# A change to a kernel

A Trainium2 kernel in Tile. Each change is traced through the code before it is run; then its result is given, and at the end why.

## The inputs

From the reference program:

~~~python
D_MODEL = 1024
BATCH = 1
SEQ = 1024
DEPTH = 1
DEC_BATCH = 8
DEC_SEQ = 4
PAST_LEN = 512
PAGE_SIZE = 128
HEAD_DIM = 64
ATT_GROUPS = ((128, 1), (512, 4), (2048, 16))
HEADS_PER_GROUP = 4
N_ATT_HEADS = HEADS_PER_GROUP * len(ATT_GROUPS)
ATT_WIDTH = N_ATT_HEADS * HEAD_DIM
SSM_HEAD_DIM = 64
SSM_WIDTH = D_MODEL
SSM_HEADS = SSM_WIDTH // SSM_HEAD_DIM
SSM_STATE = 128
SSM_GROUPS = 2
SSM_HPG = SSM_HEADS // SSM_GROUPS
SSM_CONV = 4
SSM_CHUNK = 128
XBC_WIDTH = SSM_WIDTH + 2 * SSM_GROUPS * SSM_STATE
MIX_WIDTH = ATT_WIDTH + SSM_WIDTH
IN_SPLITS = (ATT_WIDTH, 2 * ATT_WIDTH, 3 * ATT_WIDTH, 3 * ATT_WIDTH + SSM_WIDTH, 3 * ATT_WIDTH + SSM_WIDTH + XBC_WIDTH)
IN_WIDTH = IN_SPLITS[-1] + SSM_HEADS
D_FF = 128 * int(math.ceil(8 * D_MODEL / 3 / 128))
FFN_CONV = 3
EPS = 1e-6
kernel_name = 'hymba_ssd_dilated_convffn_step'
~~~

The reference program's inputs, by name, type and shape:

~~~text
x_prompt: float32 [1, 1024, 1024]
x_sample: float32 [8, 4, 1024]
cache_kv0: float32 [1, 8, 128, 2, 4, 64]
cache_kv1: float32 [1, 8, 512, 2, 4, 64]
cache_kv2: float32 [1, 8, 512, 2, 4, 64]
state_ssm: float32 [1, 8, 16, 64, 128]
state_conv: float32 [1, 8, 3, 1536]
state_ffn_conv: float32 [1, 8, 2, 5632]
norm_mix: float32 [1, 1024]
w_in: float32 [1, 1024, 4880]
q_norm: float32 [1, 64]
k_norm: float32 [1, 64]
conv_w: float32 [1, 4, 1536]
conv_b: float32 [1, 1536]
dt_bias: float32 [1, 16]
a_log: float32 [1, 16]
d_skip: float32 [1, 16]
ssm_norm: float32 [1, 1024]
w_out: float32 [1, 1792, 1024]
norm_ffn: float32 [1, 1024]
w_up: float32 [1, 1024, 5632]
ffn_conv_w: float32 [1, 3, 5632]
ffn_conv_b: float32 [1, 5632]
w_down: float32 [1, 2816, 1024]
~~~

## The kernel

This version passes the check below. Parts that the changes do not touch are left out, as marked.

~~~python
import random
from collections import deque
from contextlib import ExitStack
from functools import partial
import numpy as np
import concourse.bass as bass
import concourse.tile as tile
from concourse import mybir
F32 = mybir.dt.float32
F32R = mybir.dt.float32r
AF = mybir.ActivationFunctionType
ALU = mybir.AluOpType
AX = mybir.AxisListType
PSUM = bass.MemoryType.PSUM
DRAM = bass.MemoryType.DRAM
D = 1024
S = 1024
NB = 8
NS = 32
NT = S + NS
HD = 64
# ... lines 22 to 29 left out
CH = 352
K8 = 8
WIN = 4880
QN = 256 + 16
# ... lines 34 to 85 left out
OUTS = [
    ("y_prompt", (1, S, D)),
    ("y_sample", (NB, 4, D)),
    ("kv0p", (1, 1, 128, 2, 4, HD)),
    ("kv1p", (1, 1, 512, 2, 4, HD)),
    ("kv2p", (1, 1, S, 2, 4, HD)),
# ... lines 92 to 94 left out
    ("kv0s", (1, NB, 4, 2, 4, HD)),
    ("kv1s", (1, NB, 4, 2, 4, HD)),
    ("kv2s", (1, NB, 4, 2, 4, HD)),
# ... lines 98 to 103 left out
def raw_ap(base, offset, dims):
    return bass.AP(tensor=base.tensor, offset=base.offset + offset, ap=dims)
RAW = (F32, F32R)
BUFFERS = {
    "ident": ([128, 128], F32, 1, 0, 9), "ones": ([128, 128], F32, 1, 0, 9), "neghalf": ([128, 24], F32, 1, 0, 9),
    "rb": ([128, NT], F32, 1, 2, 9), "rtok": ([128, 9], F32, 1, 0, 9), "ss": ([128, 9], F32, 1, 0, 9),
    "rr": ([128, 9], F32, 1, 6, 9), "cw": ([128, 260], F32, 1, 0, 9),
    "triu": ([128, 128], F32, 1, 0, 6), "par": ([16, 128], F32, 1, 0, 2), "pk": ([128, 256], F32, 1, 0, 7),
    "dt": ([128, 9, 16], F32, 1, 0, 7), "acum": ([128, 8, 16], F32, 1, 0, 6), "dend": ([128, 8, 16], F32, 1, 0, 6),
    "cdec": ([128, 8, 16], F32, 1, 0, 6), "acs": ([32, 16], F32, 1, 0, 7), "dtw": ([96, 16], F32, 1, 0, 7),
    "e128": ([128, 16], F32, 1, 0, 7), "cdecs": ([128, 8, 8], F32, 1, 0, 7), "dsk": ([128, 8], F32, 1, 0, 7),
    "dsk2": ([128, 16], F32, 1, 0, 1), "rT": ([9, 128], F32, 1, 0, 9),
# ... lines 116 to 133 stand in the diff
    "smt": ([16, 136], F32, 1, 2, 3), "ats": ([128, 6, NS], F32, 1, 2, 3),
    "dt_x": ([128, 9, 16], F32, 1, 1, 1), "dt_e": ([128, 9, 16], F32, 1, 1, 1), "dt_s": ([128, 9, 16], F32, 1, 1, 1),
    "dt_q": ([128, 9, 16], F32, 1, 1, 1), "dt_p": ([128, 9, 16], F32, 1, 1, 1), "na": ([128, 16], F32, 1, 1, 1),
    "acT": ([16, 128], F32, 1, 1, 1), "acTT": ([16, 512], F32, 2, 1, 1),
    "wl": ([128, D], RAW, 3, 2, 9), "wh": ([128, D], F32R, 2, 2, 9),
    "XS": ([128, K8, NT], RAW, 1, 3, 8), "zsm": ([128, K8, NS], F32, 1, 5, 7), "ssq": ([128, NT], F32, 1, 5, 9),
    "BC": ([128, 4, S], F32, 1, 3, 5), "BCs": ([128, 4, NS], F32, 1, 3, 7), "xss": ([128, K8, NS], F32, 1, 3, 7), "stc": ([128, 12, 24], F32, 1, 2, 4), "ncv": ([128, 12, 27], F32, 1, 3, 5),
# ... lines 141 to 150 left out
    "yh": ([128, K8, NT], F32R, 1, 7, 8), "yacc": ([128, K8, NT], F32, 1, 7, 9),
    "A0h": ([128, NT], F32R, 3, 6, 7), "A0l": ([128, NT], RAW, 3, 6, 7),
    "A1h": ([128, NT], F32R, 3, 7, 7), "A1l": ([128, NT], RAW, 3, 6, 7),
    "sqs": ([128, 8, 32], F32, 1, 7, 7),
    "x2h": ([128, K8, NT], F32R, 1, 8, 9), "x2l": ([128, K8, NT], F32R, 1, 8, 9),
    "sq2": ([128, NT], F32, 1, 8, 8), "tt": ([128, CH], F32, 2, 8, 8),
    "gp": ([128, K8, NT], F32R, 1, 9, 9), "stf": ([128, 44, 16], F32, 1, 8, 9), "st_in2": ([16, 512], F32, 1, 8, 8),
    "dl": ([128, D], RAW, 4, 9, 9), "dh": ([128, D], F32R, 4, 9, 9), "fci": ([128, 1080], F32, 2, 9, 9),
    "facc": ([128, 1080], F32, 3, 9, 9), "nf": ([128, 18], F32, 8, 9, 9), "tst": ([18, 512], F32, 1, 9, 9),
}
class Memory:
    def __init__(self, nc, base, end):
# ... lines 163 to 176 stand in the diff
            for i in range(n):
                views = [nc.alloc_sbuf_tensor_at(f"{name}_{i}_{v}", shape, d, offset=at[name, i]).ap()
                         for v, d in enumerate(dt if isinstance(dt, tuple) else (dt,))]
                ring.append(tuple(views) if isinstance(dt, tuple) else views[0])
            self.rings[name] = [ring, 0]
    @staticmethod
    def place(items, base, end):
        placed, where = [], {}
        for n, (size, name, i, t0, t1) in enumerate(items):
            at = base
            for lo, hi in sorted((o, o + z) for o, z, a, b in placed if not (b < t0 or a > t1)):
                if at + size <= lo:
                    break
                at = max(at, hi)
            if at + size > end:
                return None, n
            placed.append((at, size, t0, t1))
            where[name, i] = at
        return where, None
# ... lines 196 to 205 left out
class Side:
# ... lines 207 to 209 left out
    def add(self, name, gens, width=2, gap=1):
        ent = self.q.setdefault(name, [[], [], width, gap, 0])
        ent[0] += list(gens)
    def step(self, ent, g):
        try:
            if next(g):
                self.early.append((ent, g))
        except StopIteration:
            ent[1].remove(g)
    def pre(self):
        todo, self.early = self.early, []
        for ent, g in todo:
            self.step(ent, g)
    def tick(self):
        waits = [g for _, g in self.early]
        for ent in list(self.q.values()):
            waiting, active, width, gap, left = ent
            ent[4] = max(left - 1, 0)
            if len(active) < width and waiting and not ent[4]:
                active.append(waiting.pop(0))
                ent[4] = gap
            for g in list(active):
                if not any(g is w for w in waits):
                    self.step(ent, g)
        self.q = {n: e for n, e in self.q.items() if e[0] or e[1]}
    def drain(self, names=None):
        while set(self.q) & set(names or self.q):
            self.pre()
            self.tick()
def body(tc, A):
    nc = tc.nc
    V, AC, G, T, SP = nc.vector, nc.scalar, nc.gpsimd, nc.tensor, nc.sync
# ... lines 242 to 244 left out
    def close_all():
        for st in reversed(opened):
            st.close()
        ctx.close()
    def pool(name, side="left", space=None, **kw):
        st = ExitStack()
# ... lines 251 to 255 left out
        else:
            a["side"] = side
            a["reuse_waits"] = "tile"
        a.update(kw)
        p = st.enter_context(tc.tile_pool(**a))
        opened.append(st)
        return p, st
    R = Memory(nc, (nc.sbuf_base + 127) // 128 * 128, nc.sbuf_top // 128 * 128)
    dr, dr_st = pool("dr", space=DRAM)
    qscr = [dr.tile([S, 3, 256], F32, name=f"qscr{g}") for g in range(3)]
    qs = [[dr.tile([NS, 256], F32, name=f"qs{g}{w}") for w in range(3)] for g in range(3)]
    kcat = dr.tile([NB, 144, 2, 256], F32, name="kcat")
    oscr = [dr.tile([128, 1024], F32, name=f"oscr{g}") for g in range(3)]
    rscr = dr.tile([NT], F32, name="rscr")
    ryscr = dr.tile([NT], F32, name="ryscr")
# ... lines 271 to 276 stand in the diff
    acsscr = dr.tile([16, NS], F32, name="acsscr")
    ident = R("ident")
    SP.dma_start(ident, A["ident"])
    ones = R("ones")
    G.memset(ones, 1.0)
    neghalf = R("neghalf")
    G.memset(neghalf, -0.5)
    rb = R("rb")
    rtok = R("rtok")
    ss = R("ss")
    G.memset(ss, 1.0)
# ... lines 288 to 305 left out
    xsp = R("xsp")
    dtr = R("dtr")
    G.memset(dtr, 0.0)
    pk = R("pk")
    X = [R("xh"), R("xl")]
# ... lines 311 to 315 left out
    def p_st():
        return pp.tile([128, 512], F32, name="p_st", tag="st", bufs=3)
    side = Side()
    done = set()
    def rsqrt_mean(dst, src, n, cols):
        G.tensor_scalar(dst, src, 1.0 / n, EPS, op0=ALU.mult, op1=ALU.add)
        G.tensor_tensor(dst, dst, neghalf[: dst.shape[0], :cols], op=ALU.pow)
    def r_store(r, scr):
        ps = p_st()
        T.transpose(ps[:9, :128], r, ident)
        rT = R("rT")
# ... lines 327 to 353 stand in the diff
        xt = R("xt")
        src = A["x_prompt"][0, i * 128:(i + 1) * 128, :] if i < 8 else A["x_sample"].rearrange("b t d -> (b t) d")
        SP.dma_start(xt[:rows], src)
        xts[i] = xt
    saves = []
    def x_save():
        while saves:
            SP.dma_start(*saves.pop(0))
    def x_tile(i):
        rows = 128 if i < 8 else NS
        x_save()
        xt = xts.pop(i)
        c0 = i * 128
        jk = R("jk")
        AC.activation(jk[:rows], xt[:rows], AF.Square, accum_out=ss[:rows, i:i + 1])
        rsqrt_mean(rtok[:, i:i + 1], ss[:, i:i + 1], D, 1)
        for kk in range(2):
            ps = p_st()
            for j in range(4):
                T.transpose(ps[:, j * 128:j * 128 + rows], xt[:rows, (kk * 4 + j) * 128:(kk * 4 + j + 1) * 128],
                            ident[:rows, :rows])
            pv = ps.rearrange("p (j c) -> p j c", j=4)[:, :, :rows]
            ks = slice(kk * 4, kk * 4 + 4)
            sx = R("sx")[:, :, :rows]
            V.tensor_tensor(sx, pv, g_in[:, ks, None].to_broadcast([128, 4, rows]), op=ALU.mult)
            xr = R("xr")[:, :, :rows]
            (V.tensor_copy if kk else AC.copy)(xr, pv)
            saves.append((xscr[:, ks, c0:c0 + rows], xr))
            h = X[0][:, ks, c0:c0 + rows]
            AC.copy(h, sx)
            G.tensor_tensor(X[1][:, ks, c0:c0 + rows], sx, f32(h), op=ALU.subtract)
        if i == 8:
            for p in range(2):
                V.tensor_copy(xsp[:, :, p, :], X[p][:, :, S:NT])
# ... lines 388 to 391 left out
        ps = p_st()
        T.transpose(ps[:, :8], st_g, ident[:8, :8])
        V.tensor_copy(g_in, ps[:, :8])
    def cols_load():
# ... lines 396 to 402 left out
        st = R("cst_in")
        G.memset(st[:8, 0, :], 0.0)
        def put(b, r, ap, n):
            SP.dma_start(st[r:r + n, b, :], ap)
# ... lines 407 to 416 left out
        for _ in range(4):
            yield
        ps = p_st()
        c = 0
        for b, n in ((0, 84), (1, 128), (2, 48)):
            T.transpose(ps[:, c:c + n], st[:n, b, :], ident[:n, :n])
# ... lines 423 to 425 left out
    def states_in(sp, dst, nm, rows, per, nf):
        src = A[nm].rearrange("o b i c -> (o b i) c")
        for f0 in range(0, nf, per):
            st = R(sp)[:rows, :per * 128]
            SP.dma_start(st, src[:, f0 * 128:(f0 + per) * 128])
            yield
            ps = p_st()
            for f in range(per):
                T.transpose(ps[:, f * rows:(f + 1) * rows], st[:, f * 128:(f + 1) * 128], ident[:rows, :rows])
            yield True
            AC.copy(dst[:, f0:f0 + per, :], ps[:, :per * rows].rearrange("p (f r) -> p f r", f=per))
            yield
# ... lines 438 to 444 stand in the diff
    for w, nm in enumerate(("q_norm", "k_norm")):
# ... lines 446 to 508 stand in the diff
            d, s = stores.pop(0)
# ... lines 510 to 515 stand in the diff
        SP.dma_start(b[:, :, :n], A[f"bias{g}"])
        bias_t[g] = b
    def att_gen(g, i, at):
        qt = R("qt" + at)
        full = qscr[g].rearrange("t w c -> t (w c)")
        if g == 0:
            SP.dma_start(qt, full[i * 128:(i + 1) * 128, :])
            first = i == 0
        elif g == 1:
            r, blk = divmod(i, 2)
            SP.dma_start(qt, full[blk * 512 + r:(blk + 1) * 512:4, :])
            first = blk == 0
        else:
            for e in range(2):
                SP.dma_start(qt[e * 64:(e + 1) * 64], full[2 * i + e:S:16, :])
            first = True
# ... lines 532 to 534 left out
        ps = p_st()
# ... lines 536 to 539 left out
        qT = R("qT" + at)
# ... lines 541 to 544 left out
        nk = 128 if first else 256
        sps = p_sa()
        for h in range(4):
# ... lines 548 to 551 left out
            if not first:
# ... lines 553 to 557 left out
        P = R("P" + at)
        st = R("stt")
        off = 256 - nk if g < 2 else 0
        for h in range(4):
            hb = (h % 2) * 512 + (h // 2) * nk
            V.tensor_tensor_reduce(out=P[:, h * nk:(h + 1) * nk], in0=sps[:, hb:hb + nk],
                                   in1=bias_t[g][:, h, off:off + nk], scale=1.0, scalar=-3e38,
                                   op0=ALU.add, op1=ALU.max, accum_out=st[:, 8 + h:9 + h])
        V.tensor_scalar(st[:, 0:4], st[:, 8:12], -1.0, None, op0=ALU.mult)
        yield
        for h in range(4):
            AC.activation(P[:, h * nk:(h + 1) * nk], P[:, h * nk:(h + 1) * nk], AF.Exp, bias=st[:, h:h + 1],
                          accum_out=st[:, 4 + h:5 + h])
# ... lines 571 to 573 left out
        for b in range(nb):
# ... lines 575 to 578 left out
            pts.append(ps)
        yield True
        PT = R("PT" + at)
# ... lines 582 to 587 left out
        ps = p_st()
        for j in range(2):
            for b in range(nb):
                vt = qt if b == nb - 1 else pq
                for e in range(2):
                    h = 2 * j + e
                    T.matmul(ps[e * 64:(e + 1) * 64, j * 128:(j + 1) * 128],
                             lhsT=vt[:, 512 + h * 64:512 + (h + 1) * 64],
                             rhs=PT[:, b * 512 + h * 128:b * 512 + (h + 1) * 128],
# ... lines 597 to 603 stand in the diff
            SP.dma_start(rows[i * 128:(i + 1) * 128, :], st[:, :8])
        elif g == 1:
            AC.copy(au[:, :, blk * 512 + r:(blk + 1) * 512:4], pv)
            SP.dma_start(rows[blk * 512 + r:(blk + 1) * 512:4, :], st[:, :8])
        else:
            for e in range(2):
# ... lines 610 to 615 stand in the diff
    ml = {}
    def per_b(src):
        return raw_ap(src, 0, [[1024, NB], [0, 16], [1, 1024]])
    def samp_gen(g):
        U = U_S[g]
        q = R("sq_q")
        SP.dma_start(q, per_b(qs[g][0]))
# ... lines 623 to 625 left out
        o = R("so")
        m = R(f"ml{g}")
        ml[g] = m
        def load(w, c):
            kt = R("kt")
            if g == 0:
                SP.dma_start(kt[:, :768], raw_ap(kcat, w * 256 + c * 3 * 512, [[9 * 512, 128], [512, 3], [1, 256]]))
            elif c == U - 1:
                SP.dma_start(kt, per_b(qs[g][1 + w]))
            else:
                SP.dma_start(kt, raw_ap(A[f"cache_kv{g}"], w * 256 + c * DIL[g] * 512,
                                        [[32 * 512, 128], [512, 4], [1, 256]]))
            return kt
        order = [(w, c) for w in range(2) for c in range(3 if g == 0 else U)]
        queue = list(order)
        tiles = {}
        def ahead(n):
            while queue and len(tiles) < n:
# ... lines 644 to 646 left out
                tiles[queue.pop(0)] = load(w, c)
        ahead(1)
        yield
        for w, c in order:
# ... lines 651 to 653 left out
            kt = tiles.pop((w, c))
            ahead(1)
            if w == 1 and c == 0:
                V.tensor_tensor(sc[:, :U * 16], sc[:, :U * 16], bl[:, :U * 16], op=ALU.add)
                sv = sc[:, :U * 16].rearrange("p (u e) -> p e u", e=16)
                V.tensor_reduce(m[:, 0:16], sv, op=ALU.max, axis=AX.X, negate=True)
                V.tensor_tensor(sv, sv, m[:, 0:16, None].to_broadcast([128, 16, U]), op=ALU.add)
                AC.activation(sc[:, :U * 16], sc[:, :U * 16], AF.Exp)
                V.tensor_reduce(m[:, 16:32], sv, op=ALU.add, axis=AX.X)
                yield
            if g == 0:
                for t in range(4):
                    pr = R("pr")
                    pv = pr.rearrange("p (u h d) -> p u h d", u=3, h=4)
                    kv = kt[:, :768].rearrange("p (u h d) -> p u h d", u=3, h=4)
                    s3 = sc[:, c * 48:(c + 1) * 48].rearrange("p (u t h) -> p u t h", u=3, t=4)[:, :, t, :]
                    if w == 0:
                        G.tensor_tensor(pr.rearrange("p (u e) -> p u e", u=3),
                                        kt[:, :768].rearrange("p (u e) -> p u e", u=3),
                                        q[:, None, t * 256:(t + 1) * 256].to_broadcast([128, 3, 256]), op=ALU.mult)
                        yield
                        V.tensor_reduce(s3, pv, op=ALU.add, axis=AX.X)
                    else:
                        G.tensor_tensor(pv, kv, s3[:, :, :, None].to_broadcast([128, 3, 4, 64]), op=ALU.mult)
# ... lines 678 to 686 left out
            elif w == 0:
                G.tensor_tensor(kt, kt, q, op=ALU.mult)
                yield
                V.tensor_reduce(sc[:, c * 16:(c + 1) * 16], kt.rearrange("p (e d) -> p e d", d=64), op=ALU.add,
                                axis=AX.X)
            else:
                pb = sc[:, c * 16:(c + 1) * 16, None].to_broadcast([128, 16, 64])
                dst = o if c == 0 else kt
                G.tensor_tensor(dst.rearrange("p (e d) -> p e d", d=64), kt.rearrange("p (e d) -> p e d", d=64), pb,
                                op=ALU.mult)
                yield
                if c:
                    V.tensor_tensor(o, o, kt, op=ALU.add)
# ... lines 700 to 703 left out
    def samp_comb():
# ... lines 705 to 714 left out
        ps = p_st()
# ... lines 716 to 718 left out
        V.tensor_reduce(mt[:, 0:8], ps[:16, :128].rearrange("p (b c) -> p b c", b=8), op=ALU.min, axis=AX.X)
        V.tensor_copy(mt[:, 8:136].rearrange("p (b c) -> p b c", b=8), mt[:, 0:8, None].to_broadcast([16, 8, 16]))
        yield
        ps = p_st()
# ... lines 723 to 731 left out
        V.tensor_reduce(nm[:, 0:16], nm[:, 80:128].rearrange("p (g e) -> p e g", g=3), op=ALU.add, axis=AX.X)
        yield
        ps = p_st()
# ... lines 735 to 738 left out
        V.tensor_tensor(wv, wv, nm[:, None, 16:32].to_broadcast([128, 3, 16]), op=ALU.mult)
        yield
        ps = p_st()
        for g in range(3):
            o = R("so")
            SP.dma_start(o, oscr[g])
            yield
            V.tensor_tensor(o.rearrange("p (e d) -> p e d", d=64), o.rearrange("p (e d) -> p e d", d=64),
                            nm[:, 32 + g * 16:48 + g * 16, None].to_broadcast([128, 16, 64]), op=ALU.mult)
            yield
            for j in range(2):
                for t in range(4):
                    c = (2 * g + j) * NS + t * 8
# ... lines 752 to 756 left out
        SP.dma_start(attscr[:, :, S:NT].rearrange("c p n -> p c n"), ats)
        yield
    def comb_gen():
# ... lines 760 to 781 left out
        for q in range(2):
            pf.append(p_st())
            for i in range(4):
                T.transpose(pf[q][:12, i * 128:(i + 1) * 128], e[:, q * 4 + i].rearrange("p g h -> p (g h)"), ident)
        yield True
        for q in range(2):
# ... lines 788 to 795 stand in the diff
        f_load(1)
        f_load(2)
# ... lines 798 to 808 stand in the diff
    def dt_gen():
        def tmp(name):
            return R(name)
        x, e, s, q, p = (tmp(f"dt_{n}") for n in "xesqp")
        SP.dma_start(q[:, 0, :], raw_ap(A["dt_bias"], 0, [[0, 128], [1, 16]]))
        SP.dma_start(q[:, 1, :], raw_ap(A["a_log"], 0, [[0, 128], [1, 16]]))
        V.tensor_tensor(x, dtr, q[:, None, 0, :].to_broadcast([128, 9, 16]), op=ALU.add)
# ... lines 816 to 819 left out
        AC.activation(e, e, AF.Exp, scale=-1.0)
        yield
        V.tensor_scalar(s, e, 2.0, None, op0=ALU.add)
        V.reciprocal(s, s)
        yield
        V.tensor_tensor(s, s, e, op=ALU.mult)
        V.tensor_tensor(q, s, s, op=ALU.mult)
# ... lines 827 to 830 left out
        V.scalar_tensor_tensor(p, p, 1.0, s, op0=ALU.add, op1=ALU.mult)
        V.tensor_scalar(x, x, 0.0, None, op0=ALU.max)
        V.scalar_tensor_tensor(dt, p, 2.0, x, op0=ALU.mult, op1=ALU.add)
        V.scalar_tensor_tensor(e, dt, -1.0, na[:, None, :].to_broadcast([128, 9, 16]), op0=ALU.mult, op1=ALU.mult)
# ... lines 835 to 837 left out
        ps = p_st()
# ... lines 839 to 869 left out
        ps = p_st()
# ... lines 871 to 874 left out
        SP.dma_start(acsscr, at_[:, 0:NS])
        V.tensor_tensor(at_[:, 64:128].rearrange("p (c b) -> p c b", c=8),
                        at_[:, None, 32:64:4].to_broadcast([16, 8, 8]),
                        pk[:16, 234:242, None].to_broadcast([16, 8, 8]), op=ALU.mult)
        yield
        yield
        ps = p_st()
# ... lines 882 to 887 left out
    def w_load(n):
        if n >= len(wseq):
            return
        src, nk = wseq[n]
        raw, lo = R("wl")
        SP.dma_start(raw[:, :nk * 128].rearrange("p (k c) -> p k c", k=nk), src.rearrange("(k p) c -> p k c", p=128))
        wt[n] = [None, lo, raw]
    def w_split(n, part, low):
        if n >= len(wseq):
            return
        _, nk = wseq[n]
# ... lines 899 to 901 left out
        hi, lo, raw = w
        c = slice(part * nk // 2 * 128, (part + 1) * nk // 2 * 128)
        if low:
            V.tensor_tensor(lo[:, c], raw[:, c], f32(hi[:, c]), op=ALU.subtract)
        else:
            AC.copy(hi[:, c], raw[:, c])
    def fm_unit(ps, hl, moving, c0, k0, k1):
        hi, lo, _ = hl
        for k in range(k0, k1):
            mh, ml_ = moving[k]
            c = slice(k * 128, (k + 1) * 128)
            T.matmul(ps[:, :CH], lhsT=hi[:, c], rhs=mh[:, c0:c0 + CH], start=k == 0, stop=False)
            T.matmul(ps[:, :CH], lhsT=hi[:, c], rhs=ml_[:, c0:c0 + CH], start=False, stop=False)
            T.matmul(ps[:, :CH], lhsT=lo[:, c], rhs=mh[:, c0:c0 + CH], start=False, stop=k == len(moving) - 1)
# ... lines 916 to 920 left out
    def chunk(n, moving, evac, psum=p_mm, after=None, more=None, steps=(0, 2, 2, 2), hold=None, first=0):
        held = []
        pss = []
        for j in range(3 if first else 0):
            pss.append(psum())
            fm_unit(pss[j], wt[n], moving, j * CH, 0, first)
        for j in range(3):
            if j == 0:
                w_load(n + 2)
            ps = pss[j] if first else psum()
            fm_unit(ps, wt[n], moving, j * CH, first, len(moving))
            side.pre()
            if j == 0:
                run_post(steps[0])
            held.append(partial(evac, j, ps))
# ... lines 936 to 940 left out
            if hold is None or hold in done:
                while held:
                    held.pop(0)()
# ... lines 944 to 946 left out
            side.tick()
# ... lines 948 to 951 left out
        del wt[n]
    XCH = [8, 10, 0, 1, 2, 3, 9, 11, 4, 5, 6, 7]
    win = A["w_in"][0]
    for f in XCH:
        wseq.append((win[:, 3328 + f * 128:3328 + (f + 1) * 128], 8))
    for f in range(8):
        wseq.append((win[:, 2304 + f * 128:2304 + (f + 1) * 128], 8))
    for m in range(8):
        wseq.append((A["w_out"][0, 0:768, m * 128:(m + 1) * 128], 6))
    for m in range(8):
        wseq.append((A["w_out"][0, 768:1792, m * 128:(m + 1) * 128], 8))
    PART = 2
    NP = 22 // PART
    for f in range(22):
        for u in range(2):
# ... lines 967 to 972 stand in the diff
        else:
            bias_load(2, "2")
            side.add("att", att_chain(2, "2"), 4, 2)
        side.add("kvout", [kv_out(g)], 1)
    def kv_out(g):
        keep = (128, 512, S)[g]
        dst = A[f"kv{g}p"].rearrange("a b s w h d -> (a b s) w (h d)")
        for r in range(0, keep, 128):
            for _ in range(3):
                yield
            SP.dma_start(dst[r:r + 128], qscr[g][S - keep + r:S - keep + r + 128, 1:3, :])
    def samp_rows(g, w):
        SP.dma_start(A[f"kv{g}s"].rearrange("a b t w h d -> (a b t) w (h d)")[:, w - 1, :], qs[g][w])
        if g == 0:
            ck = A["cache_kv0"].rearrange("a b r w h d -> (a b) r w (h d)")[:, :, w - 1]
            SP.dma_start(kcat[:, 0:128, w - 1], ck)
            SP.dma_start(kcat[:, 132:144, w - 1], ck[:, 0:12])
            SP.dma_start(kcat[:, 128:132, w - 1], qs[0][w].rearrange("(b t) c -> b t c", b=NB))
# ... lines 991 to 1001 stand in the diff
                if n + 2 < 9:
                    x_tile(ORDER[n + 2])
# ... lines 1004 to 1015 stand in the diff
                if n in (1, 3):
                    w_load(n // 2)
                if n in (5, 6):
                    w_split(0, n - 5, False)
# ... lines 1020 to 1034 stand in the diff
    XS, YL = R("XS")
    zsm = R("zsm")
    ssq = R("ssq")
    BC = R("BC")
    xss, BCs = R("xss"), R("BCs")
    SP.dma_start(rb, raw_ap(rscr, 0, [[0, 128], [1, NT]]))
    ncv = R("ncv")
    group_end(2)
    Xm = [(X[0][:, k], X[1][:, k]) for k in range(K8)]
    SEG = 7
    def xbc_chunk(n, f):
        ci = R(f"ci{n % 2}")
        smp = ci[:, 1027:1083].rearrange("p (b s) -> p b s", s=SEG)
        def evac(j, ps):
            c0 = j * CH
            if j == 0:
                G.memset(ci[:, 0:3], 0.0)
                G.tensor_copy(smp[:, :, 0:3], stc[:, f, :].rearrange("p (b s) -> p b s", s=3))
            w = min(CH, S - c0)
            V.tensor_tensor(ci[:, 3 + c0:3 + c0 + w], ps[:, :w], rb[:, c0:c0 + w], op=ALU.mult)
            if j == 2:
                V.tensor_tensor(smp[:, :, 3:7], ps[:, w:w + NS].rearrange("p (b t) -> p b t", t=4),
                                rb[:, S:NT].rearrange("p (b t) -> p b t", t=4), op=ALU.mult)
        def after():
            acc = R("acc")
            L = 1080
            def first():
                AC.activation(acc[:, :L], ci[:, 0:L], AF.Identity, scale=cw_x[:, 0, f:f + 1], bias=cb_x[:, f:f + 1])
                G.tensor_copy(ncv[:, f, :].rearrange("p (j s) -> p j s", s=3),
# ... lines 1064 to 1067 left out
            def last():
                dst, smp = (XS[:, f], xss[:, f]) if f < 8 else (BC[:, f - 8], BCs[:, f - 8])
                AC.activation(dst[:, :S], acc[:, :S], AF.Silu)
# ... lines 1071 to 1073 left out
            before = list(post) or [int, int]
            post.clear()
            return [before[0], first, before[1]] + [partial(tap, i) for i in (1, 2, 3)] + [last]
        chunk(n, Xm, evac, after=after, steps=(1, 1, 2, 1))
# ... lines 1078 to 1080 left out
    def ab_load():
        if ab_order:
            g, c = ab_order.pop(0)
# ... lines 1084 to 1086 left out
    def ssd_gen(g, c):
# ... lines 1088 to 1099 left out
        V.tensor_tensor(xdt.rearrange("p (h d) -> p h d", h=8), ps1.rearrange("p (h d) -> p h d", h=8),
                        dt[:, c, g * 8:g * 8 + 8, None].to_broadcast([128, 8, 64]), op=ALU.mult)
# ... lines 1102 to 1105 left out
        Ab = decays.pop((g, c))
# ... lines 1107 to 1114 left out
        G.tensor_tensor(xdw.rearrange("p (h d) -> p h d", h=8), xdt.rearrange("p (h d) -> p h d", h=8),
                        dend[:, c, g * 8:g * 8 + 8, None].to_broadcast([128, 8, 64]), op=ALU.mult)
        yield
        V.tensor_tensor(M, M, cbm[:, None, :128].to_broadcast([128, 8, 128]), op=ALU.mult)
        G.tensor_tensor(Ab, Ab, Ct[:, None, :].to_broadcast([128, 8, 128]), op=ALU.mult)
        yield
        hp = hst.get(g)
        ps = p_sa()
# ... lines 1123 to 1133 left out
        T.matmul(pss, lhsT=cbm[:, 128:256], rhs=xdw, start=True, stop=True)
        hn = R("hn")
        if hp is not None:
            G.tensor_tensor(hn.rearrange("p (h d) -> p h d", h=8), hp.rearrange("p (h d) -> p h d", h=8),
                            cdec[:, c, g * 8:g * 8 + 8, None].to_broadcast([128, 8, 64]), op=ALU.mult)
# ... lines 1139 to 1164 left out
    def ssd_go(g):
        side.add("ssd", [ssd_gen(g, c) for c in range(8)], 5, 2)
        if g:
            side.q["ssd"][3] = 1
        yield
    def comb_go():
        while "att" in side.q and (side.q["att"][0] or side.q["att"][1]):
# ... lines 1172 to 1174 left out
    side.add("comb", [comb_go()], 1)
    for g in range(2):
        need = {("x", f) for f in ((8, 10, 0, 1, 2, 3), (9, 11, 4, 5, 6, 7))[g]}
        side.add(f"ssd_go{g}", [when(need | {"att"}, partial(ssd_go, g))], 1)
    for n, f in enumerate(XCH):
# ... lines 1180 to 1194 left out
    side.add("conv_out", [when({"att", ("x", 7)}, conv_out)], 1)
    def samp_ssd():
# ... lines 1197 to 1199 left out
        SP.dma_start(Ab, raw_ap(acsscr, 0, [[0, 32], [NS, 16], [1, NS]]))
        h8 = lambda ap: ap.rearrange("p (h d) -> p h d", d=64)
        x3 = R("hT")[:, :, :96]
        V.tensor_copy(x3.rearrange("p f (r n) -> p f r n", r=3), xss[:, :, None, :].to_broadcast([128, 8, 3, NS]))
        b3 = R("b3")
        V.tensor_copy(b3.rearrange("p g (r n) -> p g r n", r=3), BCs[:, 0:2, None, :].to_broadcast([128, 2, 3, NS]))
        yield
        px = []
        for g in range(2):
# ... lines 1209 to 1211 left out
            px.append(ps)
# ... lines 1213 to 1219 left out
        for g in range(2):
            hs = slice(g * 8, g * 8 + 8)
            c = slice(g * 512, (g + 1) * 512)
            V.tensor_tensor(h8(xdt[:, c]), h8(px[g][:32]), dt[:32, 8, hs, None].to_broadcast([32, 8, 64]), op=ALU.mult)
            V.tensor_tensor(h8(xw[:, c]), h8(px[g][:96]), dtw[:, hs, None].to_broadcast([96, 8, 64]), op=ALU.mult)
        cbm = R("scbm")
        V.tensor_tensor(cbm, pb[:32, 0:64].rearrange("p (g i) -> p g i", g=2),
                        pk[:32, None, 0:32].to_broadcast([32, 2, 32]), op=ALU.mult)
# ... lines 1228 to 1236 left out
        V.tensor_tensor(M, Ab, acs[:, :, None].to_broadcast([32, 16, 32]), op=ALU.subtract)
        V.tensor_scalar(M, M, 0.0, None, op0=ALU.min)
# ... lines 1239 to 1243 left out
        for g in range(2):
            V.tensor_tensor(M[:, g * 8:g * 8 + 8], M[:, g * 8:g * 8 + 8],
                            cbm[:, None, g, :].to_broadcast([32, 8, 32]), op=ALU.mult)
        ys = R("ys")
        V.tensor_tensor(ys, xss, dsk[:, :, None].to_broadcast([128, 8, NS]), op=ALU.mult)
# ... lines 1249 to 1265 left out
        def state(c):
            g = c // 4
            st = sts.pop(c)
            if c % 4 == 0:
                Bms[g] = R("Bm")
                V.tensor_tensor(Bms[g], f32(Bt[:, g, None, :]).to_broadcast([96, 8, 128]),
                                pk[:96, 226:234, None].to_broadcast([96, 8, 128]), op=ALU.mult)
            pt = []
            for q in range(2):
                pt.append(p_st())
                for j in range(4):
                    T.transpose(pt[q][:, j * 128:(j + 1) * 128], st[:, q * 4 + j, :], ident)
# ... lines 1278 to 1281 left out
            G.tensor_tensor(st, st, cdecs[:, c, :, None].to_broadcast([128, 8, 128]), op=ALU.mult)
# ... lines 1283 to 1290 left out
            for q in range(2):
                pn.append(p_st())
# ... lines 1293 to 1296 left out
            V.tensor_tensor(mk.rearrange("p q (e d) -> p q e d", e=2),
                            ps[:, :256].rearrange("p (q e d) -> p q e d", q=2, e=2),
                            em[:, :, 2 * c:2 * c + 2, None].to_broadcast([128, 2, 2, 64]), op=ALU.mult)
            for q in range(2):
                sv = st[:, q * 4:q * 4 + 4, :].rearrange("p b n -> p (b n)")
                V.tensor_tensor(sv, sv, pn[q], op=ALU.add)
            SP.dma_start(raw_ap(A["ssm_s"], c * 128 * 128, [[128, 128], [16 * 64 * 128, NB], [1, 128]]), st)
# ... lines 1304 to 1309 left out
            if c == 7:
                samp_y.append(ys)
                done.add("ssd_s")
        side.add("ssdc", [state(c) for c in range(8)], 3, 2)
# ... lines 1314 to 1329 left out
    def z_chunk(n, f):
# ... lines 1331 to 1334 left out
        def evac(j, ps):
            c0 = j * CH
# ... lines 1337 to 1343 left out
        chunk(n, Xm, evac, after=after)
# ... lines 1345 to 1349 left out
        h, (raw, lo) = AT[c]
        AC.copy(h, raw)
    def at_low(c):
        h, (raw, lo) = AT[c]
# ... lines 1354 to 1369 left out
    side.drain({"ssd", "yg", "conv_out", "at", "kvout"})
# ... lines 1371 to 1376 left out
        ps = p_st()
# ... lines 1378 to 1397 left out
    def yg_samp():
# ... lines 1399 to 1401 left out
        V.tensor_tensor(ys, ys, zsm, op=ALU.mult)
        sq = R("sqs")
# ... lines 1404 to 1425 left out
    side.drain()
# ... lines 1427 to 1430 left out
    for m in range(8):
# ... lines 1432 to 1439 left out
        def after_s():
            def square(m=m):
                dst = ssq if m == 0 else R("sq2")
# ... lines 1443 to 1448 left out
    side.drain()
# ... lines 1450 to 1462 left out
    def d_load(f):
        if f < 22:
            raw, lo = R("dl")
            SP.dma_start(raw, A["w_down"][0, f * 128:(f + 1) * 128, :])
            dn[f] = [None, lo, raw]
    def d_split(f):
        if f < 22:
            hi = R("dh")
# ... lines 1471 to 1476 left out
    def up_chunk(n, f, u, more):
# ... lines 1478 to 1480 left out
        def evac(j, ps):
            c0 = j * CH
# ... lines 1483 to 1490 left out
        def after():
            acc = R("facc")
            L = 1072
            def first():
# ... lines 1495 to 1523 left out
    def tails_out(p):
        f0 = p * PART
        ps = p_tr()
# ... lines 1527 to 1529 left out
        st = R("tst")
        AC.copy(st, ps[:18])
        for u in range(2):
            c = u * FF + f0 * 128
            src = st[:, u * 256:(u + 1) * 256]
# ... lines 1535 to 1537 left out
    def out_half(i, q):
# ... lines 1539 to 1542 left out
        ps = p_tr()
# ... lines 1544 to 1546 left out
        dst = A["y_prompt"][0, i * 128:(i + 1) * 128, :] if i < 8 else A["y_sample"].rearrange("b t d -> (b t) d")
        c = slice(q * 512, (q + 1) * 512)
        SP.dma_start(dst[:, c], ot[:n, c])
    def down(p, last=False):
# ... lines 1551 to 1555 left out
        for n, (m, j) in enumerate(units):
            c = slice(j * CH, (j + 1) * CH)
            ps = p_dn()
            for x, f in enumerate(fs):
                hi, lo, _ = dn[f]
# ... lines 1561 to 1604 left out
def kernel(**inputs):
# ... lines 1606 to 1611 left out
    for n, a in given.items():
        arrays[f"in_{n}_dram"] = a
        A[n] = nc.dram_tensor(f"in_{n}_dram", a.shape, mybir.dt.from_np(a.dtype), kind="ExternalInput").ap()
    for i, (n, shape) in enumerate(OUTS):
        A[n] = nc.dram_tensor(f"out_{i}_dram", shape, F32, kind="ExternalOutput").ap()
# ... lines 1617 to 1620 left out
~~~

## The check

Each version is built for the chip and then run in the instruction-level simulator with its race detector on. The run must end, and the outputs must be finite and agree with the reference within bounds. A version can fail by a data race, a semaphore race, a deadlock, NaN or inf, wrong values, a read of memory that it has not written, or a refusal by the build. The simulator fills memory that was never written with NaN and refuses most reads of bytes that still belong to an earlier tile. Tile gives a tile its slot at its first write; tiles of one tag take their slots in the order in which the code first writes them, while other ready work may be reordered; a deadlock over slots is found when the kernel is built.

## Change 1, to the kernel above

~~~diff
--- before.py
+++ after.py
@@ -116,18 +116,19 @@
     "xsp": ([128, K8, 2, NS], F32R, 1, 0, 2), "dtr": ([128, 9, 16], F32, 1, 0, 2), "qg": ([128, 2, 256], F32, 1, 0, 2),
     "xh": ([128, K8, NT], F32R, 1, 0, 6), "xl": ([128, K8, NT], F32R, 1, 0, 6),
     "xt": ([128, D], F32, 4, 0, 0), "jk": ([128, D], F32, 1, 0, 0), "sx": ([128, 4, 128], F32, 2, 0, 0), "xr": ([128, 4, 128], F32, 4, 0, 0), "cst_in": ([128, 3, 128], F32, 1, 1, 1), "cst_g": ([8, 128], F32, 1, 0, 0),
-    "wql0": ([128, 4, QN], RAW, 2, 0, 2), "wqh0": ([128, 4, QN], F32R, 2, 0, 2),
-    "wql1": ([128, 4, QN], RAW, 2, 0, 1), "wqh1": ([128, 4, QN], F32R, 2, 0, 1),
-    "sb": ([128, QN], F32, 4, 0, 2), "sq": ([128, 256], F32, 3, 0, 2), "sm": ([128, 4], F32, 4, 0, 2),
-    "qo": ([128, 256], F32, 3, 0, 2),
-    "AU": ([128, 6, S], F32, 1, 1, 3.5), "stt": ([128, 12], F32, 5, 1, 3),
+    "wqkl": ([128, 4, 512], RAW, 2, 0, 1.5), "wqkh": ([128, 4, 512], F32R, 2, 0, 1.5),
+    "wvl": ([128, 4, QN], RAW, 2, 0, 2), "wvh": ([128, 4, QN], F32R, 2, 0, 2),
+    "sb": ([128, 512], F32, 3, 0, 2), "sq": ([128, 512], F32, 2, 0, 2), "sm": ([128, 8], F32, 4, 0, 2),
+    "qo": ([128, 512], F32, 2, 0, 2),
+    "AU0": ([128, 2, S], F32, 1, 1, 2), "AU1": ([128, 2, S], F32, 1, 1.5, 3), "AU2": ([128, 2, S], F32, 1, 3, 3.5),
+    "ac": ([128, S], F32, 3, 3.5, 3.5), "stt": ([128, 12], F32, 5, 1, 3),
     "bias": ([128, 4, 256], F32, 1, 1, 2), "qt": ([128, 768], F32, 4, 1, 2), "qT": ([128, 512], F32, 3, 1, 2),
     "P": ([128, 1024], F32, 2, 1, 2), "PT": ([128, 1024], F32, 1, 1, 2),
     "bias2": ([128, 4, 128], F32, 1, 3, 3), "qt2": ([128, 768], F32, 3, 3, 3), "qT2": ([128, 512], F32, 2, 3, 3),
     "P2": ([128, 512], F32, 2, 3, 3), "PT2": ([128, 512], F32, 1, 3, 3),
     "cs": ([128, 8, 3, 8], F32, 1, 3.5, 3.5), "mn": ([128, 8, 4], F32, 1, 3.5, 3.5), "ce": ([128, 8, 3, 4], F32, 1, 3.5, 3.5),
     "cwt": ([128, 8, 3, 4], F32, 1, 3.5, 3.5), "fT": ([12, S], F32, 1, 3.5, 3.5), "F": ([128, S], F32, 3, 3.5, 3.5),
-    "sq_q": ([128, 1024], F32, 1, 1, 2), "so": ([128, 1024], F32, 1, 1, 3), "kt": ([128, 1024], F32, 3, 1, 2),
+    "sq_q": ([128, 1024], F32, 1, 1, 2), "so": ([128, 1024], F32, 1, 1, 3), "kt": ([128, 1024], F32, 2, 1, 2),
     "pr": ([128, 768], F32, 2, 1, 2), "bl": ([128, 144], F32, 1, 1, 2), "sc": ([128, 144], F32, 1, 1, 2),
     "ml0": ([128, 32], F32, 1, 1, 3), "ml1": ([128, 32], F32, 1, 1, 3), "ml2": ([128, 32], F32, 1, 1, 3),
     "snm": ([128, 128], F32, 1, 2, 3), "b16": ([128, 128], F32, 1, 2, 3), "bsel": ([128, 8], F32, 1, 2, 3),
@@ -163,14 +164,15 @@
         items = sorted(((self.size((shape,)), name, i, t0, t1)
                         for name, (shape, _, n, t0, t1) in BUFFERS.items() for i in range(n)),
                        key=lambda x: (-x[0], x[1], x[2]))
-        rnd = random.Random(1)
-        for _ in range(20000):
-            at, bad = self.place(items, base, end)
+        for n in range(80000):
+            if n % 8000 == 0:
+                rnd, order = random.Random(n // 8000), list(items)
+            at, bad = self.place(order, base, end)
             if bad is None:
                 break
-            items.insert(rnd.randrange(bad), items.pop(bad))
+            order.insert(rnd.randrange(bad), order.pop(bad))
         else:
-            raise ValueError(f"no room for {items[bad]}")
+            raise ValueError(f"no room for {order[bad]}")
         self.rings = {}
         for name, (shape, dt, n, _, _) in BUFFERS.items():
             ring = []
@@ -271,6 +273,7 @@
     r2scr = dr.tile([NT], F32, name="r2scr")
     xscr = dr.tile([128, K8, NT], F32, name="xscr")
     attscr = dr.tile([6, 128, NT], F32, name="attscr")
+    attraw = dr.tile([4, 128, S], F32, name="attraw")
     stat = [dr.tile([S, 8], F32, name=f"stat{g}") for g in range(3)]
     fscr = dr.tile([NH, S], F32, name="fscr")
     acscr = dr.tile([16, S], F32, name="acscr")
@@ -327,27 +330,37 @@
         AC.copy(rT, ps[:9, :128])
         SP.dma_start(scr[0:S].rearrange("(i p) -> i p", p=128), rT[:8])
         SP.dma_start(scr[S:NT].rearrange("(o p) -> o p", o=1), rT[8:9, :NS])
-    AU = R("AU")
-    col0 = [w * 768 + g * 256 for g in range(3) for w in range(3)]
-    def wq_load(sl):
+    def wq_load(kind, g):
         out = []
-        n = QN if sl == 2 else 256
         for hf in range(2):
-            raw, lo = R(f"wql{sl % 2}")
+            raw, lo = R("wqkl" if kind == "qk" else "wvl")
             src = A["w_in"][0, hf * 512:(hf + 1) * 512, :].rearrange("(k p) c -> p k c", p=128)
-            SP.dma_start(raw[:, :, :256], src[:, :, col0[sl]:col0[sl] + 256])
-            if sl == 2:
-                SP.dma_start(raw[:, :, 256:QN], src[:, :, WIN - 16:WIN])
-            out.append([None, lo, n, raw, sl % 2])
+            if kind == "qk":
+                for w in range(2):
+                    c0 = w * 768 + g * 256
+                    SP.dma_start(raw[:, :, w * 256:(w + 1) * 256], src[:, :, c0:c0 + 256])
+                n = 512
+            else:
+                c0 = 1536 + g * 256
+                SP.dma_start(raw[:, :, :256], src[:, :, c0:c0 + 256])
+                n = 256
+                if g == 0:
+                    n = QN
+                    SP.dma_start(raw[:, :, 256:QN], src[:, :, WIN - 16:WIN])
+            out.append([None, lo, n, raw])
         return out
-    def wq_split(w, hf, kks):
-        _, lo, n, raw, odd = w[hf]
+    def wq_split(w, hf, kks, kind):
+        _, lo, n, raw = w[hf]
         if w[hf][0] is None:
-            w[hf][0] = R(f"wqh{odd}")
+            w[hf][0] = R("wqkh" if kind == "qk" else "wvh")
         hi = w[hf][0]
         c = slice(kks[0], kks[-1] + 1)
         AC.copy(hi[:, c, :n], raw[:, c, :n])
         V.tensor_tensor(lo[:, c, :n], raw[:, c, :n], f32(hi[:, c, :n]), op=ALU.subtract)
+    def pieces(kind):
+        if kind == "qk":
+            return [(hf, (k,)) for hf in range(2) for k in range(4)]
+        return [(hf, (k, k + 1)) for hf in range(2) for k in (0, 2)]
     xts = {}
     def x_load(i):
         rows = 128 if i < 8 else NS
@@ -438,7 +451,7 @@
     ORDER = [8, 0, 1, 2, 3, 4, 5, 6, 7]
     gain_load()
     x_load(ORDER[0])
-    W = {0: wq_load(0)}
+    W = {("qk", 0): wq_load("qk", 0)}
     for i in ORDER[1:4]:
         x_load(i)
     qg = R("qg")
@@ -446,63 +459,69 @@
         SP.dma_start(qg[:, w, :].rearrange("p (h d) -> p h d", h=4), raw_ap(A[nm], 0, [[0, 128], [0, 4], [1, 64]]))
     gain_cols()
     x_tile(ORDER[0])
-    for hf in range(2):
-        for kk in (0, 2):
-            wq_split(W[0], hf, (kk, kk + 1))
-    x_tile(ORDER[1])
+    for hf, kks in pieces("qk"):
+        wq_split(W["qk", 0], hf, kks, "qk")
+        if (hf, kks) == (0, (3,)):
+            x_tile(ORDER[1])
     V.tensor_scalar(qg[:, 0, :], qg[:, 0, :], 0.125, None, op0=ALU.mult)
     stores, norms = [], []
-    def qkv_unit(sl, i):
-        g, w = divmod(sl, 3)
-        n = QN if sl == 2 else 256
+    def qkv_unit(kind, g, i):
+        w = W[kind, g]
+        n = w[0][2]
         ps = p_mm()
         c0 = i * 128
-        rows = 128
-        if i < 8:
-            for k in range(K8):
-                hi, lo, _, _, _ = W[sl][k // 4]
-                kk = k % 4
-                T.matmul(ps[:, :n], lhsT=X[0][:, k, c0:c0 + 128], rhs=hi[:, kk, :n], start=k == 0, stop=False)
-                T.matmul(ps[:, :n], lhsT=X[0][:, k, c0:c0 + 128], rhs=lo[:, kk, :n], start=False, stop=False)
-                T.matmul(ps[:, :n], lhsT=X[1][:, k, c0:c0 + 128], rhs=hi[:, kk, :n], start=False, stop=k == K8 - 1)
-            side.pre()
-            src = ps[:, :n]
-        else:
-            rows = NS
-            for k in range(K8):
-                hi, lo, _, _, _ = W[sl][k // 4]
-                kk = k % 4
-                st = xsp[:, k].rearrange("p a c -> p (a c)")
-                T.matmul(ps[:64, :n], lhsT=st, rhs=hi[:, kk, :n], start=k == 0, stop=False)
-                T.matmul(ps[:64, :n], lhsT=st, rhs=lo[:, kk, :n], start=False, stop=k == K8 - 1)
-            side.pre()
-            t = R("sb")
+        rows = 128 if i < 8 else NS
+        for hf in range(2):
+            hi, lo = w[hf][:2]
+            for kk in range(4):
+                k = hf * 4 + kk
+                first, last = k == 0, k == K8 - 1
+                if i < 8:
+                    xh, xl = X[0][:, k, c0:c0 + 128], X[1][:, k, c0:c0 + 128]
+                    T.matmul(ps[:, :n], lhsT=xh, rhs=hi[:, kk, :n], start=first, stop=False)
+                    T.matmul(ps[:, :n], lhsT=xh, rhs=lo[:, kk, :n], start=False, stop=False)
+                    T.matmul(ps[:, :n], lhsT=xl, rhs=hi[:, kk, :n], start=False, stop=last)
+                else:
+                    st = xsp[:, k].rearrange("p a c -> p (a c)")
+                    T.matmul(ps[:64, :n], lhsT=st, rhs=hi[:, kk, :n], start=first, stop=False)
+                    T.matmul(ps[:64, :n], lhsT=st, rhs=lo[:, kk, :n], start=False, stop=last)
+            if hf == 0 and kind == "qk" and i < 8:
+                side.pre()
+                side.tick()
+        side.pre()
+        src = ps[:, :n]
+        if i == 8:
+            t = R("sq")
             AC.copy(t[:NS, :n], ps[32:64, :n])
             V.tensor_tensor(t[:NS, :n], ps[:NS, :n], t[:NS, :n], op=ALU.add)
             src = t[:NS, :n]
+        m = 512 if kind == "qk" else 256
         sb = R("sb")
-        AC.activation(sb[:rows, :256], src[:, :256], AF.Copy, scale=rtok[:rows, i:i + 1])
-        if sl == 2:
+        AC.activation(sb[:rows, :m], src[:, :m], AF.Copy, scale=rtok[:rows, i:i + 1])
+        if n == QN:
             AC.activation(dtr[:rows, i, :], src[:, 256:QN], AF.Copy, scale=rtok[:rows, i:i + 1])
-        if w < 2:
+        if kind == "qk":
             sq = R("sq")
-            AC.activation(sq[:rows], sb[:rows, :256], AF.Square)
+            AC.activation(sq[:rows], sb[:rows], AF.Square)
         while norms:
             norms.pop(0)()
-        dst = qscr[g][c0:c0 + 128, w, :] if i < 8 else qs[g][w]
-        if w == 2:
-            stores.append((dst, sb[:rows, :256]))
+        if kind == "v":
+            stores.append((qscr[g][c0:c0 + 128, 2, :] if i < 8 else qs[g][2], sb[:rows, :256]))
             return
         sm = R("sm")
-        V.tensor_reduce(sm[:rows], sq[:rows].rearrange("p (h d) -> p h d", h=4), op=ALU.add, axis=AX.X)
-        rsqrt_mean(sm[:rows], sm[:rows], HD, 4)
+        V.tensor_reduce(sm[:rows], sq[:rows].rearrange("p (h d) -> p h d", h=8), op=ALU.add, axis=AX.X)
+        rsqrt_mean(sm[:rows], sm[:rows], HD, 8)
         def norm():
             o = R("qo")
-            V.tensor_tensor(sq[:rows].rearrange("p (h d) -> p h d", h=4),
-                            sb[:rows, :256].rearrange("p (h d) -> p h d", h=4),
-                            sm[:rows, :, None].to_broadcast([rows, 4, 64]), op=ALU.mult)
-            V.tensor_tensor(o[:rows], sq[:rows], qg[:rows, w, :], op=ALU.mult)
-            stores.append((dst, o[:rows]))
+            V.tensor_tensor(sq[:rows].rearrange("p (h d) -> p h d", h=8),
+                            sb[:rows].rearrange("p (h d) -> p h d", h=8),
+                            sm[:rows, :, None].to_broadcast([rows, 8, 64]), op=ALU.mult)
+            V.tensor_tensor(o[:rows], sq[:rows], qg[:rows].rearrange("p w c -> p (w c)"), op=ALU.mult)
+            if i < 8:
+                stores.append((qscr[g][c0:c0 + 128, 0:2, :].rearrange("t w c -> t (w c)"), o[:rows]))
+            else:
+                for q in range(2):
+                    stores.append((qs[g][q], o[:rows, q * 256:(q + 1) * 256]))
         norms.append(norm)
     def flush(keep=0):
         while len(stores) > keep:
@@ -510,6 +529,7 @@
             SP.dma_start(d, s)
     prev = {}
     bias_t = {}
+    AUg = {}
     def bias_load(g, at):
         n = 256 if g < 2 else 128
         b = R("bias" + at)
@@ -597,7 +617,7 @@
                              start=b == 0, stop=b == nb - 1)
         yield True
         pv = ps[:, :256].rearrange("p (j c) -> p j c", j=2)
-        au = AU[:, 2 * g:2 * g + 2, :]
+        au = AUg[g]
         rows = stat[g]
         if g == 0:
             AC.copy(au[:, :, i * 128:(i + 1) * 128], pv)
@@ -610,6 +630,9 @@
                 AC.copy(au[:, :, 2 * i + e:S:16], pv[:, :, e * 64:(e + 1) * 64])
                 SP.dma_start(rows[2 * i + e:S:16, :], st[e * 64:(e + 1) * 64, :8])
         yield
+        if g < 2 and i == 7:
+            for j in range(2):
+                SP.dma_start(attraw[2 * g + j], au[:, j, :])
     def att_chain(g, at):
         gens = [att_gen(g, i, at) for i in range(8)]
         return gens
@@ -788,8 +811,12 @@
             AC.copy(fT[:, q * 512:(q + 1) * 512], pf[q][:12])
         SP.dma_start(fscr, fT)
         Fs = {}
+        acs_ = {4: AUg[2][:, 0, :], 5: AUg[2][:, 1, :]}
         def f_load(c):
             Fs[c] = R("F")
+            if c < 4:
+                acs_[c] = R("ac")
+                SP.dma_start(acs_[c], attraw[c])
             for e2 in range(2):
                 SP.dma_start(Fs[c][e2 * 64:(e2 + 1) * 64, :], raw_ap(fscr, (2 * c + e2) * S, [[0, 64], [1, S]]))
         f_load(0)
@@ -798,11 +825,11 @@
         yield
         yield
         for c in range(6):
-            (V if c % 2 else G).tensor_tensor(AU[:, c, :], AU[:, c, :], Fs.pop(c), op=ALU.mult)
+            (V if c % 2 else G).tensor_tensor(acs_[c], acs_[c], Fs.pop(c), op=ALU.mult)
             if c % 2:
                 yield
                 for x in (c - 1, c):
-                    SP.dma_start(attscr[x, :, 0:S], AU[:, x, :])
+                    SP.dma_start(attscr[x, :, 0:S], acs_[x])
             if c < 3:
                 f_load(c + 3)
         yield
@@ -967,6 +994,7 @@
             c = u * FF + f * 128
             wseq.append((A["w_up"][0, :, c:c + 128], 8))
     def group_end(g):
+        AUg[g] = R(f"AU{g}")
         if g < 2:
             bias_load(g, "")
             side.add("att", att_chain(g, ""), 4, 2)
@@ -991,11 +1019,13 @@
         done.add(("row", g, w))
         if w == 1:
             side.add("samp", [samp_gen(g)], 1)
-    for sl in range(9):
-        g, w = divmod(sl, 3)
-        if sl + 1 < 9:
-            W[sl + 1] = wq_load(sl + 1)
+    slices = [(kind, g) for g in range(3) for kind in ("qk", "v")]
+    for sl, (kind, g) in enumerate(slices):
+        nxt = slices[sl + 1] if sl < 5 else None
+        todo = pieces(nxt[0]) if nxt else []
         for n, i in enumerate(ORDER):
+            if nxt and n == (3 if sl == 0 else 0):
+                W[nxt] = wq_load(*nxt)
             if sl == 0:
                 if n + 4 < 9:
                     x_load(ORDER[n + 4])
@@ -1004,12 +1034,13 @@
                 if n == 8:
                     x_save()
                     r_store(rtok, rscr)
-            qkv_unit(sl, i)
+            qkv_unit(kind, g, i)
             flush(1)
-            if sl + 1 < 9 and n in (2, 3, 5, 6):
-                m = (2, 3, 5, 6).index(n)
-                wq_split(W[sl + 1], m // 2, (m % 2 * 2, m % 2 * 2 + 1))
-            if sl == 8:
+            if nxt and n >= (5 if nxt[0] == "v" else 3):
+                for _ in range(1 if nxt[0] == "v" or n in (3, 4, 8) else 2):
+                    if todo:
+                        wq_split(W[nxt], *todo.pop(0), nxt[0])
+            if sl == 5:
                 if n == 0:
                     stc = R("stc")
                     side.add("states", [states_in("st_in", stc, "state_conv", 24, 4, 12)], 1)
@@ -1020,15 +1051,16 @@
                 if n in (6, 7):
                     w_split(0, n - 6, True)
             side.tick()
-            if n == 1 and sl and w == 0:
+            if n == 1 and g and kind == "qk":
                 group_end(g - 1)
-            if sl == 4 and n == 3:
+            if (kind, g) == ("qk", 1) and n == 3:
                 side.add("dt", [dt_gen()])
-            if n == 2 and w:
-                samp_rows(g, w)
+            if n == 2:
+                samp_rows(g, 1 if kind == "qk" else 2)
+        assert not todo
         if sl == 0:
             side.add("cols", [cols_load()], 1)
-        del W[sl]
+        del W[kind, g]
     flush()
     side.add("sampc", [samp_comb()], 1)
     side.drain({"att", "dt", "samp", "states"})
~~~

### Trace

**Step 1. Hunks, in order.**
- BUFFERS: wql0/wqh0/wql1/wqh1 become wqkl/wqkh (512 wide) and wvl/wvh (QN wide). sb, sq, qo widen to 512 with 3, 2, 2 slots, and sm widens to 8. AU splits into AU0/AU1/AU2, `ac` is new with 3 slots, and kt drops to 2.
- Memory: the placement search restarts with new seeds.
- DRAM: `attraw` [4, 128, S].
- wq_load, wq_split, pieces: keyed by kind.
- Prelude: the first weights are split in eight pieces.
- qkv_unit: q and k in one 512-wide unit, with a side tick in mid-unit.
- att_gen: writes `AUg[g]`; i == 7 copies groups 0 and 1 to attraw.
- comb_gen: multiplies `acs_[c]`, reloaded from attraw for c < 4.
- group_end and the main loop: six slices instead of nine.

**Step 2. Space.** At time 1 the weights go from 34816 to 4·8192 + 4·4352 = 50176 bytes (+15360). sb goes 4352 to 6144, sq 3072 to 4096 and qo 3072 to 4096 (+3840). AU goes 24576 to 8192 and kt 12288 to 8192 (−20480). The net is −1280 against a version that fitted. At 1.5, AU1 adds 8192 while the (1,1) buffers leave (dt_*, na, acT, acTT, cst_in: 9088 bytes). At 2 and 3 the sum falls; at 3.5 AU2 plus three ac slots is 20480 against 24576. Time 0 grows by 19200, but lacks the attention and sample buffers. The sums do not force a refusal; the search result itself cannot be formed on paper.

**Step 3. Do wqk and AU1 collide?** group_end(1) runs at sl = 4, n = 1, while ("qk", 2) weights serve until n = 8. Intervals are 0..1.5 and 1.5..3, and the test `if not (b < t0 or a > t1)` counts equal ends as overlapping. The two are therefore placed apart.

**Step 4. Weight slots and pieces.**
- ("v", 0) loads at sl = 0, n = 3. Its four pieces go at n = 5, 6, 7, 8.
- ("qk", 1) loads at sl = 1, n = 0, after the last matmul of ("qk", 0) in code order. Its eight pieces go 1, 1, 2, 2, 2 at n = 3..7, and n = 8 finds `todo` empty.
- `assert not todo` holds for all slices.

**Step 5. qkv_unit rings.**
- For i = 8 with kind qk, `t = R("sq")` takes one slot and the later `sq` the other. For i = 8 with kind v, t takes the slot of qk i = 6; the pending norm of i = 7 writes the other.
- qo: norm n writes in unit n+1, and its store goes out by unit n+2's flush. The slot returns in unit n+3, so two suffice.
- sb: v of i = 7 stays in `stores` through qk n = 0 and leaves at n = 1, when the third slot has just been taken. Three suffice.

The 512-column output is exactly one 2 KiB bank, which is the limit the Trainium skill's PSUM page gives for one matmul. The p_mm shape is left out.

**Step 6. Sample rows.** After qk n = 1 the stores are q8, k8 (plus an older v7), and flush(1) leaves k8. At n = 2, i0 is appended and k8 goes out. samp_rows(g, 1) follows, so qs[g][1] is already written in code order. v8 goes out at n = 1, before samp_rows(g, 2).

**Step 7. Does samp_gen(0) start too early?** `if w == 1: side.add("samp", ...)` now fires at sl = 0, n = 2, where it used to fire at the second slice. The tick inside unit n = 3 writes sq_q and probably kt, declared 1..2. Yet x_load runs to n = 4 and x_tile to n = 6 on xt, jk, sx, xr, declared 0..0. The placer may put these on the same bytes. If so, sample data overwrites prompt data, or the reverse, with finite but wrong numbers. Whether they share bytes depends on a placement that the page does not settle, so this stays a possible fault.

**Step 8. att to attraw.** Generators start in order i = 0..7 and the later one ends later, so i = 7's copy of `au[:, j, :]` follows the other copies. Groups 0 and 1 fill attraw rows 0..3. Group 2 stays in AU2, read as acs_[4] and acs_[5]. Every attraw row is written before comb reads it.

**Step 9. comb_gen, the `ac` ring by hand.** `"ac": ([128, S], F32, 3, 3.5, 3.5)` has three slots, and f_load takes one for c < 4.
- Before the loop: f_load(0), f_load(1), f_load(2) give slots 0, 1, 2, filled from attraw[0], [1], [2].
- c = 0: `tensor_tensor(acs_[0], acs_[0], Fs.pop(0))` multiplies slot 0 in place. c is even, so nothing is stored. Then `if c < 3: f_load(c + 3)` calls f_load(3), and `acs_[3] = R("ac")` wraps to slot 0. `SP.dma_start(acs_[3], attraw[3])` overwrites the product.
- c = 1: slot 1 is multiplied. After the yield, `for x in (c - 1, c)` stores `acs_[0]` to attscr[0]. Slot 0 now holds raw attraw[3].

Can anything keep the old data? Any ordering by code order makes the store read what the load wrote: multiply, load, store. Fs is safe, because `Fs.pop(c)` is consumed by the multiply before the refill. `acs_` is not, because its store comes one trip later.

- c = 2: f_load(5) takes no ac slot, as f_load(4) did not at c = 1.
- c = 3: slot 0 is multiplied by F[3], then attscr[2] and attscr[3] are stored correctly. c = 4, 5 use AU2 and are right.

So attscr[0], the first head pair of group 0 over all 1024 prompt positions, receives the unnormalised output of group 1's second pair. w_out is applied to it and y_prompt is wrong.

**Step 10. What kind of failure?** The overwrite is ordered (G multiply, SP load, SP store on the same bytes), so no race follows. Every byte read was written and the data are finite unnormalised sums, so no NaN arises by this path.

**Step 11. Remaining place.** The (1,1) dt buffers may lie under AU1. dt_gen starts at sl = 2, n = 3 and has about two dozen ticks before group_end(1), plus the steps of an att generator. Its length is partly left out, so this is open.

**Step 12. Weighing.** Step 9 is certain on every schedule. Step 7 is possible and would end the same way. The forecast is a run that completes with finite outputs, y_prompt disagreeing with the reference.

Verdict before the run: it gives wrong values (chance of passing: 4 in 100).

### Result

The version read memory that it had not written, or went out of bounds.

~~~text
RuntimeError: Attempt to read data for sbuf tensor xr_3_0_94 (id: 43) accessed memory that's potentially conflicting with
  - kt_1_0_162 (line 180, 
~~~

## Trying a fix

Step 7 found this fault: in the message, cut after "(line 180,", xr_3 is slot 3 of xr (0..0), and kt_1 is slot 1 of kt (1..2). Group 0's samples must start after slice 0. Step 9's ac refill also needs its store first.

~~~diff
--- before.py
+++ after.py
@@ -829,6 +829,5 @@
             if c % 2:
                 yield
-                for x in (c - 1, c):
-                    SP.dma_start(attscr[x, :, 0:S], acs_[x])
+            SP.dma_start(attscr[c, :, 0:S], acs_[c])
             if c < 3:
                 f_load(c + 3)
@@ -1018,5 +1017,5 @@
             SP.dma_start(kcat[:, 128:132, w - 1], qs[0][w].rearrange("(b t) c -> b t c", b=NB))
         done.add(("row", g, w))
-        if w == 1:
+        if w == 2:
             side.add("samp", [samp_gen(g)], 1)
     slices = [(kind, g) for g in range(3) for kind in ("qk", "v")]
~~~

Group 0's sample generator now joins at sl = 1, n = 2, after `x_save` at sl = 0, n = 8 has issued the last reads of xr. Each product is stored before `f_load(c + 3)` refills its ac slot. BUFFERS is untouched, so the placement that built stays. Later sample starts lengthen the drain. The main risk is Step 11: dt_gen, partly left out, may outlast the first write of AU1. A pass is more likely than not. Chance of passing: 70 in 100.

The patched version passed the check.

The patched version passed; it was not run on a chip. It cures the premature sample start. It also delays groups 1 and 2 from their "qk" to their "v" slices, which the fault did not require; a condition on group 0 alone should do. "must start after slice 0" is too strong: after `x_save()` at n == 8 suffices for xr. A fourth `ac` slot could replace the earlier store, if `place` finds room for it. No run tested either hunk alone.

## Why change 1 failed

The rule is in `place` and the check: buffers whose intervals do not meet may share bytes, and most reads of bytes that belong to another tile are refused. Before the change `n == 2 and w` kept the first sample start in `sl` 1, after every `xr` store. A chip would likely be harmed (not run): where the load into `kt_1` is issued between the copy into `xr_3` and the store that reads it, the store can send sample data to `xscr`.

The trace in hindsight. Step 7 found the place but closed it as "a possible fault", and Step 12 added that it "would end the same way". It assumed an overlap yields wrong numbers, although the check refuses most reads of another tile's bytes; the refusal comes long before `comb_gen`. It also stopped at `x_tile`, n = 6. The reads last longer: `saves` delays each `xr` store to the next `x_save`, the last at n = 8. Stepping the two ticks of n = 3 puts both kt loads ahead of the store at n = 4, unless the lines left out of `samp_gen` hold one back. The 0..0 and 1..2 lifetimes were certainly broken; only the shared bytes depended on placement. Step 12 therefore ranked the faults wrongly.

Step 9's fault stands by the printed code, though no run showed it: the failing run stopped earlier, and the patched version already stores `acs_[0]` before `f_load(3)`. Step 2 left out `sm`, whose four slots widen from 4 to 8 columns; nothing turns on that.

To carry over. When a change starts a generator earlier in a kernel whose buffers share bytes by declared time intervals, check each buffer it writes against the last use, deferred reads included, of every buffer declared for the earlier phase. Where the placement shares the bytes and the older buffer is still read, a broken interval is, for most reads, refused as a foreign read before any wrong value is compared.
